# A change to a kernel

A Trainium2 kernel in Tile. Each change is traced through the code before it is run; then its result is given, and at the end why.

## The inputs

From the reference program:

~~~python
D_MODEL = 1024
BATCH = 1
SEQ = 2048
DEPTH = 1
GRID_W = 64
CTX_LEN = 256
N_MIXERS = 3
EPS = 1e-6
D_FF = -(-8 * D_MODEL // (3 * 256)) * 256
D_RNN = (4 * D_MODEL // 3) // 256 * 256
LRU_BLOCK_W = 128
LRU_BLOCKS = D_RNN // LRU_BLOCK_W
LRU_C = 8.0
CONV_W = 4
CONV_LEFT = 2
NA_HEAD_DIM = 64
NA_HEADS = D_MODEL // NA_HEAD_DIM
WIN_ROWS = 8
WIN_COLS = 16
HG_DK = 128
HG_HEADS = D_MODEL // HG_DK
HG_DV = D_MODEL // HG_HEADS
HG_CHUNK = 64
kernel_name = 'hybrid_rglru_natten_hgrn2_prefix_trunk'
_drawn_inputs = setup_inputs
def setup_inputs(seed: int = 0) -> dict:
    key = jax.random.key(seed)
    ks = iter(jax.random.split(key, 32))
    def nrm(shape, scale):
        return scale * jax.random.normal(next(ks), shape, jnp.float32)
    n_a, n_b, n_c = [len(range(kind, DEPTH, N_MIXERS)) for kind in range(N_MIXERS)]
    u = jax.random.uniform(next(ks), (n_a, 2, D_RNN), jnp.float32, 0.9, 0.999)
    s = u ** (1.0 / LRU_C)
    inp = {}
    inp['x'] = nrm((BATCH, SEQ, D_MODEL), 1.0)
    inp['c'] = nrm((BATCH, D_MODEL), 1.0)
    inp['ctx'] = nrm((BATCH, CTX_LEN, D_MODEL), 1.0)
    inp['c_ctx'] = nrm((D_MODEL,), 1.0)
    inp['mod_w'] = nrm((DEPTH, D_MODEL, 6 * D_MODEL), D_MODEL ** -0.5)
    inp['mod_b'] = nrm((DEPTH, 6 * D_MODEL), 0.02)
    inp['norm_mix_g'] = 1.0 + nrm((DEPTH, D_MODEL), 0.02)
    inp['norm_ffn_g'] = 1.0 + nrm((DEPTH, D_MODEL), 0.02)
    inp['ffn_w_gu'] = nrm((DEPTH, D_MODEL, 2 * D_FF), D_MODEL ** -0.5)
    inp['ffn_w_down'] = nrm((DEPTH, D_FF, D_MODEL), D_FF ** -0.5)
    inp['lru_w_in'] = nrm((n_a, D_MODEL, 2 * D_RNN), D_MODEL ** -0.5)
    inp['lru_conv_w'] = nrm((n_a, CONV_W, D_RNN), CONV_W ** -0.5)
    inp['lru_conv_b'] = nrm((n_a, D_RNN), 0.02)
    inp['lru_gate_w'] = nrm((n_a, 2, 2, LRU_BLOCKS, LRU_BLOCK_W, LRU_BLOCK_W), LRU_BLOCK_W ** -0.5)
    inp['lru_gate_b'] = nrm((n_a, 2, 2, D_RNN), 0.02)
    inp['lru_lambda'] = jnp.log(s) - jnp.log1p(-s)
    inp['lru_w_out'] = nrm((n_a, D_RNN, D_MODEL), D_RNN ** -0.5)
    inp['na_w_qkv'] = nrm((n_b, D_MODEL, 3 * D_MODEL), D_MODEL ** -0.5)
    inp['na_q_norm_g'] = 1.0 + nrm((n_b, NA_HEAD_DIM), 0.02)
    inp['na_k_norm_g'] = 1.0 + nrm((n_b, NA_HEAD_DIM), 0.02)
    inp['na_rpb'] = nrm((n_b, NA_HEADS, 2 * WIN_ROWS - 1, 2 * WIN_COLS - 1), 0.05)
    inp['na_w_o'] = nrm((n_b, D_MODEL, D_MODEL), D_MODEL ** -0.5)
    inp['hg_w_in'] = nrm((n_c, D_MODEL, 5 * D_MODEL), D_MODEL ** -0.5)
    inp['hg_lb_logits'] = nrm((DEPTH, D_MODEL), 0.1)
    inp['hg_norm_g'] = 1.0 + nrm((n_c, HG_DV), 0.02)
    inp['hg_w_o'] = nrm((n_c, D_MODEL, D_MODEL), D_MODEL ** -0.5)
    return inp
def setup_inputs(seed=0):
    import zlib
    import numpy as np
    out = dict(_drawn_inputs(seed))
    spreads = {}
    factors = {'ctx': 3.35, 'norm_mix_g': 3.055, 'norm_ffn_g': 8.0, 'lru_gate_b': 8.0}
    for name, (base, spread) in spreads.items():
        noise = np.random.default_rng([zlib.crc32(name.encode()), seed]).standard_normal(out[name].shape)
        drawn = base * np.exp(spread * noise) if base else spread * noise
        out[name] = __import__('jax').numpy.asarray(drawn.astype(out[name].dtype))
    for name, factor in factors.items():
        out[name] = (out[name] * factor).astype(out[name].dtype)
    return out
~~~

## The kernel

This version passes the check below. Parts that the changes do not touch are left out, as marked.

~~~python
import concourse.bass as bass
import concourse.tile as tile
from concourse import mybir
from concourse.masks import make_identity
F32 = mybir.dt.float32
F32R = mybir.dt.float32r
I32 = mybir.dt.int32
AF = mybir.ActivationFunctionType
ALU = mybir.AluOpType
PSUM = bass.MemoryType.PSUM
P = 128
D = 1024
KD = D // P
R = 1280
NB = R // P
FF = 2816
NF = FF // P
T = 2048
C = 512
NC_ = T // C
TC = 256
# ... lines 22 to 26 left out
    def tile(self, shape, dtype, *, tag, **kw):
        return self.pool[tag].tile(shape, dtype, tag=tag, **kw)
class Trunk:
    def __init__(self, tc, io):
        self.tc, self.nc, self.io = tc, tc.nc, io
# ... lines 32 to 40 left out
    def act(self, out, in_, func, bias=0.0, scale=1.0):
        return self.table(self.nc.scalar.activation(out, in_, func, bias=bias, scale=scale))
    def split_w(self, raw, name, eng_h=None, eng_l=None):
        nc = self.nc
        n = raw.shape[-1]
        pool, b = (self.wp, 3) if n == 1024 else (self.te, 2)
        h = pool.tile([P, n], F32R, tag=f"wh{n}", name=f"wh_{name}", bufs=b)
        l = pool.tile([P, n], F32R, tag=f"wl{n}", name=f"wl_{name}", bufs=b)
        if eng_h == "v":
            nc.vector.tensor_copy(h, raw)
        else:
            nc.scalar.copy(h, raw)
        (eng_l or nc.vector).tensor_tensor(out=l, in0=raw, in1=h.bitcast(F32), op=ALU.subtract)
# ... lines 54 to 60 stand in the diff
            return self.split_w(raw, name, **kw)
    def mm3(self, ps, w, x, first, last, shared=False):
        mm = self.nc.tensor.matmul
        mm(ps, w[0], x[0], start=first, stop=False, skip_group_check=shared)
        mm(ps, w[0], x[1], start=False, stop=False, skip_group_check=shared)
        mm(ps, w[1], x[0], start=False, stop=last, skip_group_check=shared)
    def bank(self, name, n=C):
        t = self.pp.tile([P, C], F32, tag="ps", name=name, bufs=7)
        return t[:, :n]
# ... lines 70 to 78 left out
        for _ in range(3):
# ... lines 80 to 84 left out
    def spread(self, y, name):
        nc = self.nc
        n = y.shape[-1]
        diag = self.sp.tile([P, n, P], F32, tag="diag", name=f"{name}_diag", bufs=1)
        nc.vector.tensor_tensor(
            out=diag, in0=self.ident.unsqueeze(1).broadcast_to((P, n, P)),
            in1=y.unsqueeze(2).broadcast_to((P, n, P)), op=ALU.mult)
# ... lines 92 to 97 stand in the diff
        make_identity(nc, self.ident)
        self.ones = cp.tile([P, P], F32, name="ones")
        nc.vector.memset(self.ones, 1.0)
        def load(key, shape):
            t = cp.tile(list(shape), F32, name=f"c_{key}")
            nc.sync.dma_start(t, io[key])
# ... lines 104 to 112 left out
    def constants_rest(self):
        nc, cp, io = self.nc, self.cp, self.io
        def load(key, shape):
            t = cp.tile(list(shape), F32, name=f"c_{key}")
            nc.sync.dma_start(t, io[key])
            return t
        self.conv_w = load("conv_w", (P, NB, 4))
        self.conv_b = load("conv_b", (P, NB))
        self.gate_b = load("gate_b", (P, 2, 2, NB))
        lam = load("lam", (P, 2 * NB))
        v = nc.vector
        t = lambda s: cp.tile([P, 2 * NB], F32, name=f"sp_{s}")
        m, e, z, z2, p = t("m"), t("e"), t("z"), t("z2"), t("p")
        v.tensor_scalar(out=m, in0=lam, scalar1=-1.0, scalar2=0.0, op0=ALU.mult, op1=ALU.max)
        v.tensor_scalar(out=e, in0=lam, scalar1=-1.0, scalar2=None, op0=ALU.mult)
        v.tensor_tensor(out=e, in0=e, in1=lam, op=ALU.min)
        self.act(e, e, AF.Exp)
        v.tensor_scalar_add(z2, e, 2.0)
        v.reciprocal(z2, z2)
        v.tensor_tensor(out=z, in0=e, in1=z2, op=ALU.mult)
        v.tensor_tensor(out=z2, in0=z, in1=z, op=ALU.mult)
        v.memset(p, 2.0 / 17)
        for k in range(15, 0, -2):
            v.tensor_tensor(out=p, in0=p, in1=z2, op=ALU.mult)
            v.tensor_scalar_add(p, p, 2.0 / k)
        v.tensor_tensor(out=p, in0=p, in1=z, op=ALU.mult)
        v.tensor_tensor(out=p, in0=p, in1=m, op=ALU.add)
        self.c_a = cp.tile([P, 2, NB], F32, name="c_a")
        self.c_t = cp.tile([P, 2, NB], F32, name="c_t")
        v.tensor_scalar_mul(self.c_a.rearrange("p d n -> p (d n)"), p, -LRU_C)
# ... lines 143 to 155 stand in the diff
        sel = self.cp.tile([P, 2], F32, name="sel")
        nc.vector.tensor_tensor(out=sel, in0=self.ident[:, 0:2], in1=self.ident[:, 2:4], op=ALU.add)
        self.mod_st, self.sel = st, sel
# ... lines 159 to 175 stand in the diff
        for i in range(4):
            nc.tensor.matmul(pc[:, i, :], rows[:, i * P : (i + 1) * P], sel,
                             start=(i == 0), stop=(i == 3), skip_group_check=True)
        kb, part = (q // 2) * 4, q % 2
        ks = slice(kb, kb + 4)
        wide = lambda t: t.unsqueeze(2).broadcast_to((P, 4, 2))
        if part == 0:
            nc.vector.tensor_tensor(out=self.B[:, ks, :], in0=pc, in1=wide(self.mod_b[:, ks]), op=ALU.add)
        else:
            nc.vector.tensor_tensor(out=self.A[:, ks, :], in0=pc, in1=wide(self.mb1[:, KD + kb : KD + kb + 4]),
                                    op=ALU.add)
            nc.vector.tensor_tensor(out=self.A[:, ks, :], in0=self.A[:, ks, :], in1=wide(self.g_mix[:, ks]),
                                    op=ALU.mult)
    def mod_rest(self, m):
# ... lines 190 to 196 stand in the diff
        for kk in range(1, KD):
            nc.vector.scalar_tensor_tensor(out=acc, in0=raw[:, kk, :], scalar=self.sc[:, kk, 0:1],
                                           in1=acc, op0=ALU.mult, op1=ALU.add)
        return lambda: self.mod_rest_sum(m, acc)
    def mod_rest_sum(self, m, acc):
        nc = self.nc
        ps = self.pp.tile([P, C], F32, tag="st", name=f"ps_modr{m}", bufs=1)[:, :1]
# ... lines 204 to 210 left out
    def norm1_stats(self, seg):
# ... lines 212 to 214 left out
        for j in range(n):
            t0 = seg * C + j * P
            xt = self.te.tile([P, D], F32, tag="xtok", name=f"xtok{seg}_{j}", bufs=1)
            nc.sync.dma_start(xt, self.io["x"][t0 : t0 + P])
            nc.scalar.activation(xt, xt, AF.Square, accum_out=ss[:, j : j + 1])
        return self.rstd_of(ss, f"rstd{seg}")
    def norm1_first(self, seg):
        nc = self.nc
# ... lines 223 to 237 stand in the diff
            if k:
                sq = self.tp.tile([P, C], F32, tag="g", name=f"sq{seg}_{k}", bufs=2)[:, :n]
            nc.scalar.activation(sq, xs[k], AF.Square)
            if k:
                (nc.vector if seg < 0 else nc.gpsimd).tensor_tensor(out=acc, in0=acc, in1=sq, op=ALU.add)
        return acc, xs
    def norm1_sums(self, seg, acc):
        nc = self.nc
        n = acc.shape[-1] // P
        ps = self.bank(f"ss_ps{seg}", n)
        for j in range(n):
            nc.tensor.matmul(ps[:, j : j + 1], acc[:, j * P : (j + 1) * P], self.ones[:, :1],
                             start=(j == 0), stop=(j == n - 1), skip_group_check=True)
        return self.rstd_of(ps, f"rstd{seg}")
    def norm1_apply(self, seg, bc, xs=None, ks=range(KD)):
        nc = self.nc
        s = 1 if seg < 0 else 0
        n = TC if seg < 0 else C
        out = []
        for k in ks:
            if xs is None:
                xr = self.te.tile([P, C], F32, tag="xr", name=f"xr{seg}_{k}", bufs=3)
                nc.sync.dma_start(xr, self.io["x_t"][seg][:, k, :])
            else:
                xr = xs[k]
# ... lines 263 to 275 stand in the diff
                l = self.hp.tile([P, C], F32R, tag="hx", name=f"hl{seg}_{k}", bufs=self.nh)
            b = self.B[:, k, s : s + 1]
            nc.scalar.activation(h, xr, AF.Identity, bias=b, scale=1.0)
            nc.vector.scalar_tensor_tensor(out=l, in0=xr, scalar=b, in1=h.bitcast(F32),
# ... lines 280 to 296 stand in the diff
        nc = self.nc
        L = TC if seg < 0 else C
        ps = self.bank(f"ps_rec{seg}_{n}", L)
        for k in range(KD):
            ws = slice(k * P, (k + 1) * P)
            self.mm3(ps, (w[0][:, ws], w[1][:, ws]), hx[k], k == 0, k == KD - 1)
        with self.tc.high_priority(offset=150):
            return self.conv(seg, n, ps, L)
    def conv(self, seg, n, ps, L):
        nc = self.nc
        X = self.tp.tile([P, C + 8], F32, tag="X", name=f"X{seg}_{n}", bufs=2)
# ... lines 308 to 319 left out
        u, uh, ul = self.u_tiles(seg, n, w_)
# ... lines 321 to 328 left out
        return dict(seg=seg, n=n, u=u, uh=uh, ul=ul, w=w_, start=start)
    def gate_unit(self, seg, n, w, hx, direct=False):
        nc = self.nc
        ps = self.bank(f"ps_gate{seg}_{n}")
        for k in range(KD):
            ws = slice(k * P, (k + 1) * P)
            self.mm3(ps, (w[0][:, ws], w[1][:, ws]), hx[k], k == 0, k == KD - 1)
        g = self.tp.tile([P, C], F32, tag="g", name=f"g{seg}_{n}", bufs=2)
        if direct:
            self.act(g, ps, AF.Gelu_apprx_tanh)
# ... lines 339 to 400 stand in the diff
                nc.sync.dma_start(self.d_rec[n], hb[:, 2:])
            else:
# ... lines 403 to 413 stand in the diff
        self.d_rec = [self.dp.tile([P, C], F32, name=f"d_rec{n}") for n in range(NB)]
        self.d_rg = [self.dp.tile([P, NB, C], F32, name=f"d_rg{c}") for c in range(NC_)]
        self.d_x1 = [self.dp.tile([P, KD, C], F32, name=f"d_x1{c}") for c in range(NC_)]
# ... lines 417 to 527 stand in the diff
        if t is None:
            t = self.te.tile([P, C], F32, tag="xr", name=f"rec_{n}", bufs=3)
            nc.sync.dma_start(t, self.d_rec[n])
        nc.vector.tensor_tensor(out=g, in0=t, in1=g, op=ALU.mult)
        nc.sync.dma_start(self.d_rg[NC_ - 1][:, n, :], g)
    def rg_parts(self, c, tags):
        nc = self.nc
        rg = []
        for n in range(NB):
            raw = self.temp(tags, "rgr", f"rgr{c}_{n}")
# ... lines 538 to 541 left out
                h, l = (self.hp.tile([P, C], F32R, tag="h2", name=f"rg{s}{c}_{n}", bufs=20) for s in "hl")
# ... lines 543 to 546 left out
    def x1_of(self, c, d, ps, ts, acc, tags):
        nc = self.nc
        n = ts.stop - ts.start
        x1 = self.temp(tags, "x1", f"x1_{c}_{d}_{ts.start}")[:, :n]
# ... lines 551 to 555 left out
    def square_sum(self, c, d, x1, acc, tags):
# ... lines 557 to 560 left out
        else:
            sq = self.temp(tags, "sq", f"sq{c}_{d}")[:, :n]
            nc.scalar.activation(sq, x1, AF.Square)
            nc.vector.tensor_tensor(out=acc, in0=acc, in1=sq, op=ALU.add)
    def bc_of(self, c, acc, name):
        nc = self.nc
        n = acc.shape[-1] // P
        ps = self.pp.tile([P, C], F32, tag="st", name=f"ss_ps{name}", bufs=1)[:, :n]
        for j in range(n):
            nc.tensor.matmul(ps[:, j : j + 1], acc[:, j * P : (j + 1) * P], self.ones[:, :1],
# ... lines 571 to 579 stand in the diff
            ps = [self.bank(f"ps_wo{c}_{dg}{i}") for i in range(4)]
            for np_ in range(NB // 2):
                w = self.unit(self.io["w_out"][dg, np_], f"wo{c}_{dg}{np_}")
                for i in range(4):
                    for j in range(2):
                        n = 2 * np_ + j
                        ws = slice(j * C + i * P, j * C + (i + 1) * P)
# ... lines 587 to 590 left out
    def w_out_halves(self, c, rg, tags, beside):
# ... lines 592 to 594 left out
        for t in range(2):
            ts = slice(t * H, (t + 1) * H)
            acc = both[:, ts]
            ps = [self.bank(f"ps_wo{c}_{t}{i}") for i in range(4)]
            for np_ in range(NB // 2):
                ws2 = [self.unit(self.io["w_out"][dg, np_], f"wo{c}_{t}{dg}{np_}") for dg in range(2)]
                for d in range(KD):
                    for j in range(2):
                        n = 2 * np_ + j
                        w = ws2[d // 4]
                        ws = slice(j * C + (d % 4) * P, j * C + (d % 4 + 1) * P)
# ... lines 606 to 609 left out
            for i in range(KD // 2):
                two = self.temp(tags, "x1", f"x1_{c}_{i}_{t}")[:, :].rearrange("p (d t) -> p d t", d=2)
                nc.sync.dma_start(two, self.io["x_t"][c][:, 2 * i : 2 * i + 2, ts])
                for e in range(2):
                    d, x1 = 2 * i + e, two[:, e, :]
# ... lines 615 to 620 left out
    def norm2(self, c, k, h, l, ts, bc):
        nc = self.nc
        n = ts.stop - ts.start
        x1 = self.tp.tile([P, C], F32, tag="x1", name=f"x1n_{c}_{k}_{ts.start}", bufs=self.nx)[:, :n]
# ... lines 625 to 632 left out
        return tuple(self.hp.tile([P, C], F32R, tag="h2", name=f"h2{s}{c}_{k}", bufs=20) for s in "hl")
    def up_mm(self, c, f, ab, ps, h2, t=None):
        w = self.unit(self.io["gu"][f, ab], f"gu{c}_{f}_{ab}_{t}")
        ts = slice(0, C) if t is None else slice(t * C // 2, (t + 1) * C // 2)
        for k in range(KD):
            ws = slice(k * P, (k + 1) * P)
# ... lines 639 to 642 left out
        s = self.tp.tile([P, C], F32, tag="silu", name=f"silu{c}_{f}", bufs=2)
# ... lines 644 to 650 left out
    def ffn_up(self, c, h2, after, second_half=None):
# ... lines 652 to 669 left out
    def ffn_down(self, c, a, after=None):
        nc, io = self.nc, self.io
        for dg in range(2):
            ps = [self.bank(f"ps_dn{c}_{dg}{i}") for i in range(4)]
            for fp in range(NF // 2):
                w = self.unit(io["down"][dg, fp], f"dn{c}_{dg}{fp}")
                for i in range(4):
                    for j in range(2):
                        f = 2 * fp + j
                        ws = slice(j * C + i * P, j * C + (i + 1) * P)
                        self.mm3(ps[i], (w[0][:, ws], w[1][:, ws]), a[f], f == 0, f == NF - 1)
                if after:
                    after(dg, fp)
            for i in range(4):
                d = 4 * dg + i
                x1 = self.tp.tile([P, C], F32, tag="x1", name=f"x1o_{c}_{d}", bufs=self.nx)
                nc.sync.dma_start(x1, self.d_x1[c][:, d, :])
                nc.vector.scalar_tensor_tensor(out=x1, in0=ps[i], scalar=self.modv[:, 24 + d : 25 + d], in1=x1,
                                               op0=ALU.mult, op1=ALU.add)
# ... lines 689 to 698 stand in the diff
        def beside_out(t, np_):
            if t == 1 and np_ == 1:
                half.append(self.bc_of(top, half[0], f"{top}_0"))
            if t == 1 and np_ >= 2:
                for k in range(3 * (np_ - 2), min(3 * (np_ - 1), KD)):
                    self.norm2(top, k, *h2[k], slice(0, H), half[1])
        for acc in self.w_out_halves(top, self.rg_parts(top, T2), T2, beside_out):
            half.append(acc)
        acc1 = half[-1]
        def second_half():
            bc1 = self.bc_of(top, acc1, f"{top}_1")
            for k in range(KD):
                self.norm2(top, k, *h2[k], slice(H, C), bc1)
        for c in range(top, -1, -1):
            def beside_up(f, c=c):
                for g in sums:
                    g()
# ... lines 716 to 729 stand in the diff
                    k = fp - 3
                    h2.append(self.h2_tiles(c - 1, k))
                    self.norm2(c - 1, k, *h2[k], slice(0, C), bc[0])
            self.ffn_down(c, a, beside_down)
    def run(self):
        tc = self.tc
        with (
            tc.tile_pool(name="cp", bufs=1) as self.cp,
            tc.tile_pool(name="sp", bufs=2) as self.sp,
            tc.tile_pool(name="dp", bufs=1, space=bass.MemoryType.DRAM) as self.dp,
            tc.tile_pool(name="pp", bufs=1, space=PSUM) as self.pp,
            tc.tile_pool(name="wp", bufs=3) as self.wp,
        ):
            with (
                tc.tile_pool(name="s1a", bufs=1) as pa,
                tc.tile_pool(name="s1b", bufs=1) as pb,
# ... lines 746 to 753 stand in the diff
                tc.tile_pool(name="t2", bufs=1, reuse_waits="tile") as self.tp,
                tc.tile_pool(name="act", bufs=1, reuse_waits="tile") as self.ap_,
                tc.tile_pool(name="h2", bufs=1, reuse_waits="tile") as self.hp,
            ):
                self.te = self.tp
                self.sweep2()
def kernel(**inputs):
# ... lines 761 to 770 left out
    def wrow(a):
        m = a.shape[0] // P
        return a.reshape(m // 2, 2, P, 2, C).transpose(3, 0, 2, 1, 4).reshape(2, m // 2, P, 2 * C)
    arrays = {
        "x": x,
        "ctx": v["ctx"][0],
# ... lines 777 to 783 stand in the diff
        "g_ffn": cols(v["norm_ffn_g"][0]),
        "w_gate": wcol(w_in[:, :R]),
        "w_rec": wcol(w_in[:, R:]),
        "gate_w": v["lru_gate_w"][0].transpose(2, 3, 0, 1, 4).reshape(NB, P, 4 * P),
        "conv_w": v["lru_conv_w"][0].reshape(4, NB, P).transpose(2, 1, 0),
# ... lines 789 to 797 left out
    io = {k: nc.dram_tensor(f"in_{k}", a.shape, F32, kind="ExternalInput").ap() for k, a in arrays.items()}
    io["out"] = nc.dram_tensor("out_t", (NC_, P, KD, C), F32, kind="ExternalOutput").ap()
# ... lines 800 to 804 left out
~~~

## The check

Each version is built for the chip and then run in the instruction-level simulator with its race detector on. The run must end, and the outputs must be finite and agree with the reference within bounds. A version can fail by a data race, a semaphore race, a deadlock, NaN or inf, wrong values, a read of memory that it has not written, or a refusal by the build. The simulator fills memory that was never written with NaN and refuses most reads of bytes that still belong to an earlier tile. Tile gives a tile its slot at its first write; tiles of one tag take their slots in the order in which the code first writes them, while other ready work may be reordered; a deadlock over slots is found when the kernel is built. The race detector takes semaphore waits and drains, with what follows from them, as order. Queue order serves between TensorE's matmuls and transposes, except in the row-tile case below; on another engine it does not order a compute instruction's write after an earlier compute instruction's read, whatever the distance. It also counts as data races, when nothing orders them, two engines on one PSUM bank and 32-partition quadrant, reads included; two matmuls from different row tiles of one tiling mode into one bank and quadrant; and two Pool instructions in which different Q7 cores both read or both write the same 16 partitions, the cores being counted from each operand's start partition. A wait on an engine's compute instruction covers its earlier compute instructions. Most reads of SBUF or PSUM bytes last written under another tensor's name are refused, padding included.

## Change 1, to the kernel above

~~~diff
--- before.py
+++ after.py
@@ -54,7 +54,7 @@
         return h, l
     def unit(self, src, name, **kw):
         n = src.shape[-1]
-        pool, b = (self.wp, 4) if n == 1024 else (self.te, 1)
+        pool, b = (self.wp, 3) if n == 1024 else (self.te, 1)
         with self.tc.high_priority(offset=self.w_off):
             raw = pool.tile([P, n], F32, tag=f"raw{n}", name=f"raw_{name}", bufs=b)
             self.nc.sync.dma_start(raw, src)
@@ -92,6 +92,11 @@
         ps = self.bank(f"{name}_bc", n * P)
         nc.tensor.matmul(ps, self.ones, diag.rearrange("p n t -> p (n t)"), start=True, stop=True)
         return ps
+    def bc_sbuf(self, ps, name):
+        n = ps.shape[-1]
+        bc = self.sp.tile([P, C], F32, tag="bc", name=f"bc{name}", bufs=2)[:, :n]
+        self.nc.scalar.copy(bc, ps)
+        return bc
     def constants(self):
         nc, cp, io = self.nc, self.cp, self.io
         self.ident = cp.tile([P, P], F32, name="ident")
@@ -143,13 +148,14 @@
         v.tensor_scalar_mul(self.c_t.rearrange("p d n -> p (d n)"), p, 0.5 * LRU_C)
         self.state = cp.tile([P, 2, NB], F32, name="state")
         self.halo = cp.tile([P, NB, 4], F32, name="halo")
+        self.edge = cp.tile([P, NB, 3, 2], F32, name="edge")
     def mod_first(self):
         nc = self.nc
         self.A = self.cp.tile([P, KD, 2], F32, name="A_mix")
         self.B = self.cp.tile([P, KD, 2], F32, name="B_mix")
-        z = self.tp.tile([P, KD, P], F32, tag="a", name="mod_z", bufs=self.ng)
+        z = self.wp.tile([P, KD, P], F32, tag="raw1024", name="mod_z", bufs=3)
         nc.gpsimd.memset(z, 0.0)
-        st = self.tp.tile([P, KD, P], F32R, tag="r", name="mod_st", bufs=self.ng)
+        st = self.te.tile([P, KD, P], F32R, tag="xtok", name="mod_st", bufs=1)
         nc.vector.tensor_copy(z[:, :, 0:2], self.sc)
         nc.vector.tensor_copy(st, z)
         nc.vector.tensor_tensor(out=st[:, :, 2:4], in0=self.sc, in1=st[:, :, 0:2].bitcast(F32), op=ALU.subtract)
@@ -159,17 +165,15 @@
     def mod_quarter(self, q):
         nc, st, sel = self.nc, self.mod_st, self.sel
         ps = self.bank(f"ps_mod{q}")
-        for kp in range(KD // 2):
-            u = q * 4 + kp
-            tag, pool, b = (("raw1024", self.wp, 4), ("i", self.tp, self.ng), ("a", self.tp, self.ng))[u % 3]
-            raw = pool.tile([P, 2 * C], F32, tag=tag, name=f"raw_modf{u}", bufs=b)
-            nc.sync.dma_start(raw, self.io["mod_f"][q, kp])
-            h, l = self.split_w(raw, f"modf{u}")
-            for j in range(2):
-                k = 2 * kp + j
-                for w in (h, l):
-                    nc.tensor.matmul(ps, st[:, k, :], w[:, j * C : (j + 1) * C],
-                                     start=(k == 0 and w is h), stop=(k == KD - 1 and w is l))
+        for k in range(KD):
+            raw = self.tp.tile([P, C], F32, tag="i", name=f"raw_modf{q}_{k}", bufs=self.ni)
+            nc.sync.dma_start(raw, self.io["mod_f"][q, k])
+            h = self.tp.tile([P, C], F32R, tag="a", name=f"wh_modf{q}_{k}", bufs=self.na)
+            l = self.tp.tile([P, C], F32R, tag="a", name=f"wl_modf{q}_{k}", bufs=self.na)
+            nc.scalar.copy(h, raw)
+            nc.vector.tensor_tensor(out=l, in0=raw, in1=h.bitcast(F32), op=ALU.subtract)
+            for w in (h, l):
+                nc.tensor.matmul(ps, st[:, k, :], w, start=(k == 0 and w is h), stop=(k == KD - 1 and w is l))
         rows = self.tp.tile([P, C], F32, tag="g", name=f"mod_rows{q}", bufs=2)
         nc.scalar.copy(rows, ps)
         pc = self.pp.tile([P, C], F32, tag="st", name=f"ps_modc{q}", bufs=1)[:, :8].rearrange("p (i s) -> p i s", s=2)
@@ -190,7 +194,7 @@
         nc = self.nc
         if m == 2 * KD:
             self.modv = self.cp.tile([P, 32], F32, name="modv")
-        raw = self.wp.tile([P, KD, P], F32, tag="raw1024", name=f"raw_mod{m}", bufs=4)
+        raw = self.wp.tile([P, KD, P], F32, tag="raw1024", name=f"raw_mod{m}", bufs=3)
         nc.sync.dma_start(raw, self.io["mod_w"][m])
         acc = self.te.tile([P, P], F32, tag="macc", name=f"macc{m}", bufs=2)
         nc.vector.tensor_scalar_mul(acc, raw[:, 0, :], self.sc[:, 0, 0:1])
@@ -223,15 +227,14 @@
         n = TC if seg < 0 else C
         src = self.io["ctx_t"] if seg < 0 else self.io["x_t"][seg]
         xs = []
-        for k in range(0, KD, 2):
+        w = C // n
+        for k in range(0, KD, w):
             if seg < 0:
-                t = self.te.tile([P, 2, n], F32, tag="u", name=f"xc{k}", bufs=self.nu)
-            elif k < 6:
-                t = self.tp.tile([P, 2, n], F32, tag="r", name=f"x0_{k}", bufs=self.ng)
+                t = self.te.tile([P, w, n], F32, tag="u", name=f"xc{k}", bufs=self.nu)
             else:
-                t = self.te.tile([P, 2, n], F32, tag="xtok", name=f"x0_{k}", bufs=1)
-            nc.sync.dma_start(t, src[:, k : k + 2, :])
-            xs += [t[:, 0, :], t[:, 1, :]]
+                t = self.tp.tile([P, w, n], F32, tag="r", name=f"x0_{k}", bufs=self.nr)
+            nc.sync.dma_start(t, src[:, k : k + w, :])
+            xs += [t[:, j, :] for j in range(w)]
         acc = self.tp.tile([P, C], F32, tag="X", name=f"acc{seg}", bufs=2)[:, :n]
         for k in range(KD):
             sq = acc
@@ -263,13 +266,7 @@
             nc.vector.scalar_tensor_tensor(out=xr, in0=xr, scalar=self.A[:, k, s : s + 1], in1=bc,
                                            op0=ALU.mult, op1=ALU.mult)
             if seg < 0:
-                if k >= 6:
-                    hl = self.te.tile([P, 2, TC], F32R, tag="xr", name=f"hc{k}", bufs=3)
-                elif k % 2 == 0:
-                    two = self.tp.tile([P, 2, 2, TC], F32R, tag="ria"[k // 2], name=f"hc{k}", bufs=self.ng)
-                    hl = two[:, 0]
-                else:
-                    hl = two[:, 1]
+                hl = self.hp.tile([P, 2, TC], F32R, tag="hx", name=f"hc{k}", bufs=self.nh)
                 h, l = hl[:, 0, :], hl[:, 1, :]
             else:
                 h = self.hp.tile([P, C], F32R, tag="hx", name=f"hh{seg}_{k}", bufs=self.nh)
@@ -280,17 +277,19 @@
                                            op0=ALU.add, op1=ALU.subtract)
             out.append((h, l))
         return out
-    def slot(self, tag, seg, n, w, dt=F32, dirs=None):
-        width = C + 2
-        shape = [P, width] if dirs is None else [P, 2, width]
-        pool, bufs = (self.te, self.nu) if dirs is None else (self.tp, self.ng)
+    def slot(self, tag, seg, n, w, dt=F32):
         if seg >= 0:
-            t = pool.tile(shape, dt, tag=tag, name=f"{tag}{seg}_{n}", bufs=bufs)
-            return t[:, :w] if dirs is None else t[:, :, :w]
-        shape = [P, 2, TC] if dirs is None else [P, 2, 2, TC]
+            return self.te.tile([P, C + 2], dt, tag=tag, name=f"{tag}{seg}_{n}", bufs=self.nu)[:, :w]
         if n % 2 == 0:
-            self.packed[tag] = pool.tile(shape, dt, tag=tag, name=f"{tag}c_{n}", bufs=bufs)
+            self.packed[tag] = self.te.tile([P, 2, TC], dt, tag=tag, name=f"{tag}c_{n}", bufs=self.nu)
         return self.packed[tag][:, n % 2]
+    def gate_slot(self, tag, seg, n, d, w):
+        bufs = dict(r=self.nr, i=self.ni, a=self.na)[tag]
+        if seg >= 0:
+            return self.tp.tile([P, C + 2], F32, tag=tag, name=f"{tag}{seg}_{n}_{d}", bufs=bufs)[:, :w]
+        if d == 0:
+            self.packed[tag] = self.tp.tile([P, 2, TC], F32, tag=tag, name=f"{tag}c_{n}", bufs=bufs)
+        return self.packed[tag][:, d]
     def u_tiles(self, seg, n, w):
         return (self.slot("u", seg, n, w), self.slot("uh", seg, n, w, F32R), self.slot("ul", seg, n, w, F32R))
     def rec_unit(self, seg, n, w, hx):
@@ -339,62 +338,62 @@
             return g
         nc.scalar.copy(g, ps)
         nc.sync.dma_start(self.d_g[n][:, seg * C : (seg + 1) * C], g)
-    def z_units(self, units):
-        gw = {}
+    def z_unit(self, U, gw):
+        nc = self.nc
+        seg, w, n = U["seg"], U["w"], U["n"]
+        U["dirs"] = (0,) if 0 <= seg < NC_ - 1 else (0, 1)
+        cuts = [(0, w)] if w <= C else [(0, w - TC), (w - TC, w)]
+        U["r"], U["i"] = [], []
+        for d in range(2):
+            r = self.gate_slot("r", seg, n, d, w)
+            i = self.gate_slot("i", seg, n, d, w)
+            U["r"].append(r)
+            U["i"].append(i)
+            for q, dst in ((1, i), (0, r)):
+                ws = slice((2 * d + q) * P, (2 * d + q + 1) * P)
+                wg = (gw[0][:, ws], gw[1][:, ws])
+                for a, b in cuts:
+                    ps = self.bank(f"ps_z{seg}_{n}_{d}{q}_{a}", b - a)
+                    self.mm3(ps, wg, (U["uh"][:, a:b], U["ul"][:, a:b]), True, True)
+                    self.act(dst[:, a:b], ps, AF.Sigmoid, bias=self.gate_b[:, d, q, n : n + 1])
+            nc.gpsimd.tensor_tensor(out=i, in0=i, in1=U["u"], op=ALU.mult)
+            s0 = U["start"]
+            if d not in U["dirs"]:
+                nc.sync.dma_start(self.d_ab[n][:, 0, s0 : s0 + w], r)
+                nc.sync.dma_start(self.d_ab[n][:, 1, s0 : s0 + w], i)
+            elif d == 1 and seg == NC_ - 1:
+                nc.gpsimd.tensor_copy(self.edge[:, n, 0, :], r[:, 0:2])
+                nc.gpsimd.tensor_copy(self.edge[:, n, 1, :], i[:, 0:2])
+    def a_tables(self, units):
         for U in units:
-            w, n = U["w"], U["n"]
-            if n not in gw:
-                gw[n] = self.unit(self.io["gate_w"][n], f"gw{U['seg']}_{n}", eng_h="v", eng_l=self.nc.gpsimd)
-            r = self.slot("r", U["seg"], n, w, dirs=2)
-            i = self.slot("i", U["seg"], n, w, dirs=2)
-            U["r"], U["i"] = r, i
-            cuts = [(0, w)] if w <= C else [(0, w - TC), (w - TC, w)]
-            for d in range(2):
-                for q, dst in ((0, r), (1, i)):
-                    ws = slice((2 * d + q) * P, (2 * d + q + 1) * P)
-                    wg = (gw[n][0][:, ws], gw[n][1][:, ws])
-                    for a, b in cuts:
-                        ps = self.bank(f"ps_z{U['seg']}_{n}_{d}{q}_{a}", b - a)
-                        self.mm3(ps, wg, (U["uh"][:, a:b], U["ul"][:, a:b]), True, True)
-                        self.act(dst[:, d, a:b], ps, AF.Sigmoid, bias=self.gate_b[:, d, q, n : n + 1])
-    def a_tables(self, units):
-        nc = self.nc
+            n = U["n"]
+            U["a"] = []
+            for d in U["dirs"]:
+                a, r = self.gate_slot("a", U["seg"], n, d, U["w"]), U["r"][d]
+                U["a"].append(a)
+                self.act(a, r, AF.Exp, scale=self.c_a[:, d, n : n + 1])
+                self.act(r, r, AF.Tanh, scale=self.c_t[:, d, n : n + 1])
         for U in units:
-            n, w = U["n"], U["w"]
-            a = self.slot("a", U["seg"], n, w, dirs=2)
-            U["a"] = a
-            for d in range(2):
-                self.act(a[:, d, :], U["r"][:, d, :], AF.Exp, scale=self.c_a[:, d, n : n + 1])
-                self.act(U["r"][:, d, :], U["r"][:, d, :], AF.Tanh, scale=self.c_t[:, d, n : n + 1])
-            nc.gpsimd.tensor_tensor(out=U["i"], in0=U["i"],
-                                    in1=U["u"].unsqueeze(1).broadcast_to((P, 2, w)), op=ALU.mult)
-        for U in units:
-            self.act(U["r"], U["r"], AF.Sqrt)
+            for d in U["dirs"]:
+                self.act(U["r"][d], U["r"][d], AF.Sqrt)
     def a_unit(self, U):
         nc = self.nc
         seg, n, w, s0 = U["seg"], U["n"], U["w"], U["start"]
-        a, r = U["a"], U["r"]
-        nc.vector.scalar_tensor_tensor(out=r, in0=a, scalar=1.0, in1=r, op0=ALU.add, op1=ALU.mult)
-        nc.vector.tensor_tensor(out=r, in0=r, in1=U["i"], op=ALU.mult)
-        h = U["i"][:, 0, :]
-        init = 0.0 if seg < 0 else self.state[:, 0, n : n + 1]
-        nc.vector.tensor_tensor_scan(out=h, data0=a[:, 0, :], data1=r[:, 0, :], initial=init,
-                                     op0=ALU.mult, op1=ALU.add)
+        for d in U["dirs"]:
+            a, r, i = U["a"][d], U["r"][d], U["i"][d]
+            nc.vector.scalar_tensor_tensor(out=r, in0=a, scalar=1.0, in1=r, op0=ALU.add, op1=ALU.mult)
+            nc.vector.tensor_tensor(out=r, in0=r, in1=i, op=ALU.mult)
+            step = 1 - 2 * d
+            nc.vector.tensor_tensor_scan(out=i[:, ::step], data0=a[:, ::step], data1=r[:, ::step],
+                                         initial=0.0 if seg < 0 else self.state[:, d, n : n + 1],
+                                         op0=ALU.mult, op1=ALU.add)
+        h, hb = U["i"]
         if seg < NC_ - 1:
             nc.gpsimd.tensor_copy(self.state[:, 0, n : n + 1], h[:, w - 1 : w])
         if seg < 0:
-            h2 = U["i"][:, 1, :]
-            nc.vector.tensor_tensor_scan(out=h2[:, ::-1], data0=a[:, 1, ::-1], data1=r[:, 1, ::-1],
-                                         initial=0.0, op0=ALU.mult, op1=ALU.add)
-            nc.gpsimd.tensor_copy(self.state[:, 1, n : n + 1], h2[:, 0:1])
+            nc.gpsimd.tensor_copy(self.state[:, 1, n : n + 1], hb[:, 0:1])
         elif seg == NC_ - 1:
-            e = slice(s0, s0 + 64)
-            nc.sync.dma_start(self.d_hf[n][:, e], h[:, :64])
-            nc.sync.dma_start(self.d_ab[n][:, 0, e], a[:, 1, :64])
-            nc.sync.dma_start(self.d_ab[n][:, 1, e], r[:, 1, :64])
-            hb = U["i"][:, 1, :]
-            nc.vector.tensor_tensor_scan(out=hb[:, ::-1], data0=a[:, 1, ::-1], data1=r[:, 1, ::-1],
-                                         initial=self.state[:, 1, n : n + 1], op0=ALU.mult, op1=ALU.add)
+            nc.gpsimd.tensor_copy(self.edge[:, n, 2, :], h[:, 0:2])
             nc.gpsimd.tensor_copy(self.state[:, 1, n : n + 1], hb[:, 2:3])
             nc.vector.tensor_tensor(out=hb[:, 2:], in0=hb[:, 2:], in1=h[:, 2:], op=ALU.add)
             if n < NB - 4:
@@ -403,11 +402,9 @@
                 self.rec[n] = hb[:, 2:]
         else:
             nc.sync.dma_start(self.d_hf[n][:, s0 : s0 + w], h)
-            nc.sync.dma_start(self.d_ab[n][:, 0, s0 : s0 + w], a[:, 1, :])
-            nc.sync.dma_start(self.d_ab[n][:, 1, s0 : s0 + w], r[:, 1, :])
     def sweep1(self):
         nc, io = self.nc, self.io
-        self.nu, self.ng, self.nh = 5, 4, 24
+        self.nu, self.nr, self.ni, self.na, self.nh = 5, 9, 9, 6, 24
         self.d_g = [self.dp.tile([P, T], F32, name=f"d_g{n}") for n in range(NB)]
         self.d_hf = [self.dp.tile([P, T], F32, name=f"d_hf{n}") for n in range(NB)]
         self.d_ab = [self.dp.tile([P, 2, T], F32, name=f"d_ab{n}") for n in range(NB)]
@@ -417,111 +414,136 @@
         self.packed, self.rec = {}, {}
         self.constants()
         self.mod_first()
-        self.mod_quarter(0)
         acc, xs = {}, {}
         acc[-1], xs[-1] = self.norm1_first(-1)
+        acc[0], xs[0] = self.norm1_first(0)
+        self.mod_quarter(0)
+        y = {s: self.norm1_sums(s, acc[s]) for s in (-1, 0)}
         self.mod_quarter(1)
-        yc = self.norm1_sums(-1, acc[-1])
-        acc[0], xs[0] = self.norm1_first(0)
-        self.mod_quarter(2)
-        bc = {-1: self.spread(yc, "n1c")}
-        y0 = self.norm1_sums(0, acc[0])
+        bc = {s: self.bc_sbuf(self.spread(y[s], f"n1_{s}"), f"n1_{s}") for s in (-1, 0)}
         low, high = range(KD // 2), range(KD // 2, KD)
-        hx = {-1: self.norm1_apply(-1, bc[-1], xs[-1], low)}
-        self.mod_quarter(3)
-        bc[0] = self.spread(y0, "n1_0")
-        hx[0] = self.norm1_apply(0, bc[0], xs[0], low)
-        hx[-1] += self.norm1_apply(-1, bc[-1], xs[-1], high)
-        hx[0] += self.norm1_apply(0, bc[0], xs[0], high)
-        self.constants_rest()
+        hx = {s: self.norm1_apply(s, bc[s], xs[s], low) for s in (-1, 0)}
         jobs = []
+        ends = {}
         for p in range(NC_):
-            sizes = [2] * 5 if p == 0 else [3, 3, 3, 1]
-            ends = [sum(sizes[: i + 1]) - 1 for i in range(len(sizes))]
-            last = p == NC_ - 1
-            gates = 0
-            for n in range(NB):
-                jobs.append(("rec", p, n))
-                if n - 1 in ends:
-                    jobs.append(("z", p, n - 1))
-                if n == 0 and p > 0:
-                    jobs.append(("z", p - 1, NB - 1))
-                if not last or n % 2:
-                    jobs.append(("gate", p, gates))
+            sizes = [5, 5] if 0 < p < NC_ - 1 else [3, 3, 3, 1]
+            ends[p] = [sum(sizes[: i + 1]) - 1 for i in range(len(sizes))]
+            if p < NC_ - 1:
+                for n in range(NB):
+                    jobs.append(("rec", p, n))
+                    if n:
+                        jobs += [("gate", p, n - 1), ("z", p, n - 1)]
+                jobs += [("gate", p, NB - 1), ("z", p, NB - 1)]
+            else:
+                jobs += [("rec", p, 0), ("rec", p, 1)]
+                gates = 0
+                for n in range(2, NB):
+                    jobs += [("rec", p, n), ("z", p, n - 2)]
+                    if n % 2 == 0:
+                        jobs.append(("gate", p, gates))
+                        gates += 1
+                for n in (NB - 2, NB - 1):
+                    jobs += [("gate", p, gates), ("z", p, n)]
                     gates += 1
-            if last:
-                jobs += [("gate", p, n) for n in range(gates, NB - 3)]
-                jobs.append(("z", p, NB - 1))
-                jobs += [("gate", p, n) for n in range(NB - 3, NB)]
+                jobs += [("gate", p, n) for n in range(gates, NB)]
         work = [j for j in jobs if j[0] != "z"]
         W, ahead = {}, 0
+        def fetch(upto):
+            nonlocal ahead
+            while ahead < len(work) and ahead <= upto:
+                k, p, n = work[ahead]
+                W[work[ahead]] = self.unit(io["w_rec" if k == "rec" else "w_gate"][n], f"{k}{p}_{n}",
+                                           eng_h="v", eng_l=nc.gpsimd)
+                ahead += 1
+        self.w_off = 0
+        fetch(1)
+        self.mod_quarter(2)
+        self.mod_quarter(3)
+        for s in (-1, 0):
+            hx[s] += self.norm1_apply(s, bc[s], xs[s], high)
+        self.constants_rest()
         rest = list(range(2 * KD, 5 * KD))
+        spans = (range(2, 9), range(1, 7), range(1, 7), range(0, 5))
         pend, sums = [], []
         y = None
         for job in jobs:
             kind, p, n = job
             self.w_off = 0 if job == jobs[0] else 200
             if kind != "z":
-                at = work.index(job)
-                while ahead < len(work) and ahead <= at + 2:
-                    k2, p2, n2 = work[ahead]
-                    W[work[ahead]] = self.unit(io["w_rec" if k2 == "rec" else "w_gate"][n2], f"{k2}{p2}_{n2}",
-                                               eng_h="v", eng_l=nc.gpsimd)
-                    ahead += 1
+                fetch(work.index(job) + 2)
             if kind == "rec":
                 w = W.pop(job)
                 for s in ([-1, 0] if p == 0 else [p]):
                     pend.append(self.rec_unit(s, n, w, hx[s]))
                 if p < NC_ - 1 and n == 5:
                     y = self.norm1_stats(p + 1)
-                if p < NC_ - 1 and n == 8:
-                    hx[p + 1] = self.norm1_apply(p + 1, self.spread(y, f"n1_{p + 1}"))
+                if p < NC_ - 1 and n == 8 + (p == 0):
+                    b = self.bc_sbuf(self.spread(y, f"n1_{p + 1}"), f"n1_{p + 1}")
+                    hx[p + 1] = self.norm1_apply(p + 1, b)
                 for f in sums:
                     f()
                 sums = []
-                for _ in range(1 + n % 2):
-                    if 0 < p < NC_ - 1 and rest:
-                        sums.append(self.mod_rest(rest.pop(0)))
+                if n in spans[p]:
+                    sums.append(self.mod_rest(rest.pop(0)))
             elif kind == "gate":
                 direct = p == NC_ - 1 and n >= NB - 3
                 g = self.gate_unit(p, n, W.pop(job), hx[p], direct)
                 if direct:
                     self.rg_last(n, g)
             else:
-                units = [U for U in pend if (max(U["seg"], 0), U["n"]) <= (p, n)]
-                pend = [U for U in pend if (max(U["seg"], 0), U["n"]) > (p, n)]
-                self.z_units(units)
-                self.a_tables(units)
+                gw = self.unit(io["gate_w"][n], f"gw{p}_{n}", eng_h="v", eng_l=nc.gpsimd)
+                units = [U for U in pend if (max(U["seg"], 0), U["n"]) == (p, n)]
                 for U in units:
-                    self.a_unit(U)
-                if (p, n) == (NC_ - 1, NB - 1):
-                    for n2 in range(NB - 3):
-                        g = self.te.tile([P, C], F32, tag="u", name=f"g3_{n2}", bufs=self.nu)
+                    self.z_unit(U, gw)
+                if n in ends[p]:
+                    units = [U for U in pend if (max(U["seg"], 0), U["n"]) <= (p, n)]
+                    pend = [U for U in pend if (max(U["seg"], 0), U["n"]) > (p, n)]
+                    self.a_tables(units)
+                    for U in units:
+                        self.a_unit(U)
+                if p == NC_ - 1 and n >= NB - 2:
+                    for n2 in range(5) if n == NB - 2 else range(5, NB - 3):
+                        g = self.te.tile([P, C + 2], F32, tag="u", name=f"g3_{n2}", bufs=self.nu)[:, :C]
                         nc.sync.dma_start(g, self.d_g[n2][:, (NC_ - 1) * C :])
                         self.act(g, g, AF.Gelu_apprx_tanh)
                         self.rg_last(n2, g)
     def temp(self, tags, key, name, two=False):
         tag, bufs = tags[key]
         return self.tp.tile([P, 2, C] if two else [P, C], F32, tag=tag, name=name, bufs=bufs)
-    def a_back(self, c, n, tags):
-        nc = self.nc
-        cs = slice(c * C, (c + 1) * C)
-        ab = self.temp(tags, "ab", f"ab{c}_{n}", two=True)
-        hf = self.temp(tags, "hfr", f"hfr{c}_{n}")
-        g = self.temp(tags, "gr", f"gr{c}_{n}")
-        nc.sync.dma_start(ab, self.d_ab[n][:, :, cs])
-        nc.sync.dma_start(hf, self.d_hf[n][:, cs])
-        nc.sync.dma_start(g, self.d_g[n][:, cs])
-        self.act(g, g, AF.Gelu_apprx_tanh)
-        hb = ab[:, 1, :]
-        st = self.state[:, 1, n : n + 1]
-        nc.vector.tensor_tensor_scan(out=hb[:, ::-1], data0=ab[:, 0, ::-1], data1=ab[:, 1, ::-1],
-                                     initial=st, op0=ALU.mult, op1=ALU.add)
-        if c > 0:
-            nc.vector.tensor_copy(st, hb[:, 0:1])
-        nc.vector.tensor_tensor(out=hf, in0=hf, in1=hb, op=ALU.add)
-        nc.vector.tensor_tensor(out=hf, in0=hf, in1=g, op=ALU.mult)
-        nc.sync.dma_start(self.d_rg[c][:, n, :], hf)
+    def back_load(self, c, n, tags):
+        nc = self.nc
+        end = C - 2 if c == NC_ - 2 else C
+        cs = slice(c * C, c * C + end)
+        t = {k: self.temp(tags, "ld", f"{k}{c}_{n}") for k in ("br", "bi", "bh", "bg")}
+        srcs = (self.d_ab[n][:, 0], self.d_ab[n][:, 1], self.d_hf[n])
+        for j, (k, src) in enumerate(zip(("br", "bi", "bh"), srcs)):
+            nc.sync.dma_start(t[k][:, :end], src[:, cs])
+            if end < C:
+                nc.vector.tensor_copy(t[k][:, end:], self.edge[:, n, j, :])
+        nc.sync.dma_start(t["bg"], self.d_g[n][:, c * C : (c + 1) * C])
+        t["ba"] = self.temp(tags, "ld", f"ba{c}_{n}")
+        return t
+    def back(self, c, units, tags):
+        nc = self.nc
+        for n, t in units:
+            self.act(t["bg"], t["bg"], AF.Gelu_apprx_tanh)
+        for n, t in units:
+            self.act(t["ba"], t["br"], AF.Exp, scale=self.c_a[:, 1, n : n + 1])
+            self.act(t["br"], t["br"], AF.Tanh, scale=self.c_t[:, 1, n : n + 1])
+        for n, t in units:
+            self.act(t["br"], t["br"], AF.Sqrt)
+        for n, t in units:
+            a, r, i, hf, g = (t[k] for k in ("ba", "br", "bi", "bh", "bg"))
+            nc.vector.scalar_tensor_tensor(out=r, in0=a, scalar=1.0, in1=r, op0=ALU.add, op1=ALU.mult)
+            nc.vector.tensor_tensor(out=r, in0=r, in1=i, op=ALU.mult)
+            st = self.state[:, 1, n : n + 1]
+            nc.vector.tensor_tensor_scan(out=i[:, ::-1], data0=a[:, ::-1], data1=r[:, ::-1],
+                                         initial=st, op0=ALU.mult, op1=ALU.add)
+            if c > 0:
+                nc.vector.tensor_copy(st, i[:, 0:1])
+            nc.vector.tensor_tensor(out=hf, in0=hf, in1=i, op=ALU.add)
+            nc.vector.tensor_tensor(out=hf, in0=hf, in1=g, op=ALU.mult)
+            nc.sync.dma_start(self.d_rg[c][:, n, :], hf)
     def rg_last(self, n, g):
         nc = self.nc
         t = self.rec.get(n)
@@ -571,9 +593,7 @@
                              start=(j == 0), stop=(j == n - 1), skip_group_check=True)
         y = self.rstd_of(ps, f"rstd2_{name}")
         bps = self.spread(y, f"n2_{name}")
-        bc = self.sp.tile([P, C], F32, tag="bc", name=f"bc{name}", bufs=2)[:, : n * P]
-        nc.scalar.copy(bc, bps)
-        return bc
+        return self.bc_sbuf(bps, name)
     def w_out(self, c, rg, tags):
         acc = self.temp(tags, "acc", f"acc{c}")
         for dg in range(2):
@@ -689,10 +709,10 @@
                 nc.sync.dma_start(io["out"][c][:, d, :], x1)
     def sweep2(self):
         self.nx = 3
-        T2 = dict(ab=("ab", 1), hfr=("ld", 5), gr=("ld", 5), rgr=("ld", 5), x1=("x1", self.nx), sq=("silu", 2),
+        T2 = dict(ld=("ld", 10), rgr=("ld", 10), x1=("x1", self.nx), sq=("silu", 2),
                   acc=("acc", 1))
         top = NC_ - 1
-        sums = []
+        sums, loads = [], {}
         h2 = [self.h2_tiles(top, k) for k in range(KD)]
         H = C // 2
         half = []
@@ -716,14 +736,25 @@
                 sums.clear()
                 if c == top and 12 <= f < 12 + KD:
                     sums.append(self.mod_rest(5 * KD + f - 12))
-                if c > 0 and f in (6, 12):
-                    for n in range(5):
-                        self.a_back(c - 1, (f // 6 - 1) * 5 + n, T2)
+                if c == top:
+                    for n in range(NB):
+                        if f == 4 + n * 9 // 5:
+                            self.back(c - 1, [(n, loads.pop(n))], T2)
+                        if f == 3 + n * 9 // 5:
+                            loads[n] = self.back_load(c - 1, n, T2)
             a = self.ffn_up(c, h2, beside_up, second_half if c == top else None)
             if c > 0:
                 acc = self.w_out(c - 1, self.rg_parts(c - 1, T2), T2)
                 h2, bc = [], []
             def beside_down(dg, fp, c=c):
+                if c > 1:
+                    s = dg * (NF // 2) + fp
+                    for m in range(5):
+                        if s == 4 * m + 3:
+                            self.back(c - 2, [(n, loads.pop(n)) for n in (2 * m, 2 * m + 1)], T2)
+                        if s == 4 * m + 1:
+                            for n in (2 * m, 2 * m + 1):
+                                loads[n] = self.back_load(c - 2, n, T2)
                 if c > 0 and dg == 0 and fp == 2:
                     bc.append(self.bc_of(c - 1, acc, f"{c - 1}"))
                 if c > 0 and dg == 0 and 3 <= fp < 3 + KD:
@@ -746,8 +777,8 @@
                 tc.tile_pool(name="s1c", bufs=1) as pc,
                 tc.tile_pool(name="s1d", bufs=1) as pd,
             ):
-                groups = (("raw512", "wh512", "wl512", "macc", "xtok", "uh", "ul"), ("r", "a"), ("hx",),
-                          ("xr", "u", "i", "X", "g"))
+                groups = (("raw512", "wh512", "wl512", "macc", "xtok", "uh", "ul", "X", "u"), ("hx",), ("r", "a"),
+                          ("i", "xr", "g"))
                 self.te = self.tp = self.hp = ByTag((pa, pb, pc, pd), groups)
                 self.sweep1()
             with (
@@ -777,7 +808,7 @@
         "x_t": tm(x, C),
         "ctx_t": tm(v["ctx"][0], TC)[0],
         "cc": np.stack([cols(v["c"][0]), cols(v["c_ctx"])], axis=2),
-        "mod_f": v["mod_w"][0][:, : 2 * D].reshape(4, 2, P, 2, 2, C).transpose(4, 3, 0, 2, 1, 5).reshape(4, 4, P, 2 * C),
+        "mod_f": v["mod_w"][0][:, : 2 * D].reshape(KD, P, 2, 2, C).transpose(3, 2, 0, 1, 4).reshape(4, KD, P, C),
         "mod_w": wcol(v["mod_w"][0]).reshape(48, P, KD, P),
         "mod_b": cols(v["mod_b"][0]),
         "g_mix": cols(v["norm_mix_g"][0]),
~~~

### Trace

1. Hunks in diff order.
- `unit`: `raw1024` goes from 4 to 3 slots.
- `bc_sbuf`: new ScalarE copy from a PSUM bank to `sp` tag `bc`, 2 slots.
- `edge`: new constant `[P, NB, 3, 2]`.
- `mod_first`: `mod_z` moves to `raw1024`, `mod_st` to `xtok`.
- `mod_quarter`: one load per k, tags `i` and `a`.
- `mod_rest`: `raw1024` with 3 slots.
- `norm1_first` and `norm1_apply`: new tags for `x0` (`r`) and `hc` (`hx`).
- `slot`/`gate_slot`: `r`, `i`, `a` become one tile per direction for `seg >= 0`.
- `z_unit`, `a_tables`, `a_unit`: `z_unit` takes one unit at a time; raw r and i*u go to `d_ab`.
- `sweep1`: new counts 5, 9, 9, 6, 24; new job order; the `g3` loop is split.
- `back_load`/`back`: the backward tables move to sweep 2.
- `bc_of`, `T2`, `beside_up`, `beside_down`: `ld` has 10 slots.
- Groups reordered; `mod_f` reshaped.

2. Is the `mod_f` layout right? Columns split as a*1024 + b*512 + c, and `transpose(3, 2, 0, 1, 4)` gives (b, a, k, p, c), so q = 2b + a. The consumer takes `kb, part = (q // 2) * 4, q % 2`, that is 4b and a. It agrees. Quarters 0 and 1 precede `low`; quarters 2 and 3 precede `high`.

3. Startup slots. `x0` takes 8 of 9 `r` slots and is read last by the `high` apply, before any `z`. `xc` takes 4 of 5 `u`. The two `acc` tiles fill both `X` slots until `norm1_sums`. `mod_st` holds the one `xtok` slot through quarter 3, and `norm1_stats(1)` comes later. In `mod_quarter` each k takes one `i` and two of six `a`, the `a` released by its matmuls. `hx` takes 8 for the context and 16 for segment 0, exactly 24. No cycle here.

4. `hx` for segment 1 is made at `n == 8 + (p == 0)`, so n = 9, after the `rec_unit(-1, 9)` in the same job. Eight context slots then come free; the other eight wait for `gate(0, 9)`, whose operands do not depend on segment 1. Other ready work may go ahead, so that closes.

5. Gate slots. In p = 0 a group of 3 has, per n, one packed context tile and two segment-0 tiles: 9 `r`, 9 `i`. `a` needs one packed plus one, as `U["dirs"]` is `(0,)` for segment 0: 6. All fit.
In p = 1 a group of 5 writes 10 `r`, but the direction-1 tiles go straight out by `dma_start(self.d_ab[n][:, 0, ...], r)` and are released; five stay. `a` needs 5.
In p = 3 a group of 3 takes 6 `r`, 6 `i`, 6 `a`. `rec[6..8]` keep three `i` tiles and unit 9 adds two. Enough.

6. The backward values. `d_ab` now holds sigmoid r and i*u. `back` forms Exp with `c_a`, Tanh with `c_t`, Sqrt, then (a+1)*r*i and the reversed scan. That is the same chain as `a_unit` for d = 1, with d = 1 indices.

7. The edge. Lines elsewhere fix segment 3's extra width: `hb[:, 2:]` are its own 512 columns, so columns 0 and 1 are 1534 and 1535. `back_load` for c = 2 reads `end = C - 2` columns from DRAM and the last two from `edge[:, n, j, :]`, with j = 0, 1, 2 for r, i, h. `z_unit` writes 0 and 1 before r is overwritten; `a_unit` writes 2. All three are written before sweep 2.

8. Sweep 2 `ld` slots. For the top chunk, n*9//5 is 0, 1, 3, 5, 7, 9, 10, 12, 14, 16. At f = 4, n = 0 is run back, then n = 1 is loaded; the last, n = 9, loads at 19 and runs at 20, below 22. `ba` is written in `back` before the next load. In `beside_down` two units fill 8 slots plus two `ba`, 10, and steps end at s = 19. No stall.

9. `mod_rest`: `spans` hold 7, 6, 6 and 5, total 24, equal to `range(16, 40)`. The final callback at p = 3, n = 4 runs at n = 5.

10. The `g3` loop reads `self.d_g[n2][:, (NC_ - 1) * C :]`. Are those columns written before? Their only writer is `gate_unit(3, n2, ...)` without `direct`, that is n2 below 7. The p = 3 jobs by hand: `rec 0`, `rec 1`; then n = 2..9 adds a gate where `n % 2 == 0`, at 2, 4, 6, 8: gates 0, 1, 2, 3. So `gates` is 4. The pair loop adds `gate 4, z 8` and `gate 5, z 9`, leaving `gates` at 6. Then `range(gates, NB)` adds gates 6, 7, 8, 9, all after `z 9`.
At `z 8` the loop takes `range(5)`: rows 0 to 4, whose gates have all run. At `z 9` it takes `range(5, NB - 3)`, which is 5 and 6. Row 5 is written. Row 6 is not: `gate(3, 6)` is the next job.

11. Does anything else give `d_g[6]` columns 1536 to 2047 content? Segments 0 to 2 write columns 0 to 1535 of that row. The old schedule put five gates at odd n, then 5 and 6 by `range(gates, NB - 3)`, before its final `z`. That order is gone. Tile's dependency follows code order, so the load of `g3_6` takes no wait on the later gate; the later store is ordered after the read. The load fetches DRAM bytes that nothing has written.

12. What follows: `self.act(g, g, AF.Gelu_apprx_tanh)` on the NaN fill, then `rg_last(6, g)` multiplies it with `self.rec[6]` and stores row 6 of `d_rg[3]`, which feeds every output column through `w_out`.

13. Space. Per-direction tiles keep r, i, a at 24 × 2056 bytes, as before (12 × 4112). `raw1024` loses 4096, `edge` adds 240, sweep 2 `ld` gains 6144. The whole total cannot be formed because tags in omitted lines count too; no sign of a refusal.

14. Weighing. The certain fault on every schedule is the load of `g3_6` before `gate(3, 6)`. Nothing earlier deadlocks or races in the printed lines. The forecast is a read of never-written memory; it could also be reported as NaN downstream, since the fill is NaN, but the read is the first event.

Verdict before the run: it reads memory that it has not written, or goes out of bounds (chance of passing: 4 in 100).

### Result

The version produced NaN or inf.

~~~text
NonfiniteError: d_g6_87 has 65536 nan elements, 100%
~~~

## Trying a fix

Steps 10 and 11 found this fault. The 65536 nan elements are 128 partitions times 512 columns, the part of `d_g6` that `g3_6` loads at `z 9`. A repair can put `gate(3, 6)` before that load.

~~~diff
--- before.py
+++ after.py
@@ -443,7 +443,7 @@
                         jobs.append(("gate", p, gates))
                         gates += 1
-                for n in (NB - 2, NB - 1):
-                    jobs += [("gate", p, gates), ("z", p, n)]
-                    gates += 1
+                for n, stop in ((NB - 2, 5), (NB - 1, NB - 3)):
+                    jobs += [("gate", p, g) for g in range(gates, stop)] + [("z", p, n)]
+                    gates = stop
                 jobs += [("gate", p, n) for n in range(gates, NB)]
         work = [j for j in jobs if j[0] != "z"]
~~~

From 4, the loop emits gate 4, `z 8`, gates 5 and 6, `z 9`; the direct gates 7 to 9 follow. Every row that a `g3` load names is then stored earlier in code order. The order of `work`, and so of the weight fetches, is unchanged, and no tile or count is added. The risk is a second fault in sweep 2, hidden by the first; the edge, state and `ld` arithmetic there looks sound. Chance of passing: 87 in 100.

The patched version passed the check.

The run confirms that the reordered job list passes in the simulator; the patched version was not run on a chip. The patch cures the fault: it moves one job, `gate(3, 6)`, ahead of `z 9` and leaves the weight fetch order, tiles and counts alone. All it gives up is that gate's place after `z 9`. The second fault in sweep 2 that the forecast allowed for did not show.

## Why change 1 failed

The rule that decides the case is stated in the check: memory never written holds NaN. Tile's dependencies follow code order, so a writer that the code places after a load cannot protect it.

The kernel before the change ran `range(gates, NB - 3)`, gates 5 and 6, ahead of its last `z`, and that protected the same load.

A chip would be harmed too: by the code order it would take whatever those DRAM bytes held into row 6 (not run).

The trace in hindsight. The real cause was reached in step 10. Step 14 expected the failure to be reported as a read of never-written memory, or as NaN "downstream"; the message instead reports NaN at the source of that same load. Step 12's "feeds every output column" holds only within the top chunk, since `d_rg[3]` serves 512 of the 2048 tokens. Step 7 takes segment 3's start from left-out lines of `conv`. The patched version keeps the edge, slot and backward-table changes, so it clears the doubts of steps 2 to 9 as far as the simulator tests them. Step 13's "`ld` gains 6144" is a net figure: five more slots of 2048 bytes add 10240 to `ld`, and the dropped `ab` tag gives back 4096.

To carry over. When a change reorders a job list, list by hand which jobs precede each load from a DRAM scratch row, and check that every row that is loaded, up to the last index of each split loop, has its writer earlier in code order.
